# A change to a kernel

A Trainium2 kernel in Tile. Each change is traced through the code before it is run; then its result is given, and at the end why.

## The inputs

From the reference program:

~~~python
D_MODEL = 1024
BATCH = 1
SEQ = 256
DEPTH = 2
N_MIXERS = 2
N_HEADS = 16
HEAD_DIM = 64
ATTN_WIDTH = N_HEADS * HEAD_DIM
FOX_BLOCK = 128
FOX_IN = 4 * ATTN_WIDTH + N_HEADS
NSA_GROUPS = 4
NSA_REP = N_HEADS // NSA_GROUPS
KV_WIDTH = NSA_GROUPS * HEAD_DIM
CMP_LEN = 32
CMP_STRIDE = 16
CMP_HIDDEN = 256
SEL_LEN = 64
N_SELECT = 8
SEL_QCHUNK = 32
WINDOW = 512
WIN_BLOCK = 128
N_BRANCH = 3
NSA_IN = 2 * ATTN_WIDTH + 6 * KV_WIDTH + N_BRANCH * N_HEADS
ROPE_THETA = 500000.0
ROPE_DIM = HEAD_DIM // 4
NORM_EPS = 1e-6
NEG = -1e30
FORCE = 1e6
N_FOX = (DEPTH + 1) // 2
N_NSA = DEPTH // 2
DEPTH_2 = 1
N_HEADS_2 = D_MODEL // HEAD_DIM
N_SB_HEADS = N_HEADS_2 // 2
N_DIL_HEADS = N_HEADS_2 - N_SB_HEADS
SB_WIDTH = N_SB_HEADS * HEAD_DIM
DIL_WIDTH = N_DIL_HEADS * HEAD_DIM
MIX_WIDTH = SB_WIDTH + DIL_WIDTH
IN_WIDTH = 3 * SB_WIDTH + 3 * DIL_WIDTH
DILATED_PATTERNS = ((128, 1), (512, 4), (2048, 16))
Q_BLOCK = 128
D_FF = ((8 * D_MODEL + 3 * 256 - 1) // (3 * 256)) * 256
def setup_inputs(seed=0):
    out = dict(first_inputs(seed))
    for name, value in second_inputs(seed + 1).items():
        if name != "x":
            out[name + "_2"] = value
    for name, value in third_inputs(seed + 2).items():
        if name != "x":
            out[name + "_3"] = value
    return out
def setup_inputs(seed=0):
    import zlib
    import numpy as np
    out = dict(_drawn_inputs(seed))
    spreads = {}
    factors = {'nsa_pe_k': 8.0,
     'ln1_g_2': 2.707,
     'ln1_b_2': 2.738,
     'b_ada_3': 8.0,
     'norm_mix_g_3': 8.0,
     'pool_scale_3': 8.0,
     'norm_ffn_g_3': 34.53,
     'norm_final_g_3': 9.214}
    for name, (base, spread) in spreads.items():
        noise = np.random.default_rng([zlib.crc32(name.encode()), seed]).standard_normal(out[name].shape)
        drawn = base * np.exp(spread * noise) if base else spread * noise
        out[name] = __import__('jax').numpy.asarray(drawn.astype(out[name].dtype))
    for name, factor in factors.items():
        out[name] = (out[name] * factor).astype(out[name].dtype)
    return out
~~~

## The kernel

This version passes the check below. Parts that the changes do not touch are left out, as marked.

~~~python
import math
from contextlib import ExitStack
import numpy as np
import concourse.bass as bass
import concourse.tile as tile
from concourse import mybir
F32 = mybir.dt.float32
F32R = mybir.dt.float32r
BF = mybir.dt.bfloat16
I32 = mybir.dt.int32
U32 = mybir.dt.uint32
AF = mybir.ActivationFunctionType
OP = mybir.AluOpType
PSUM = bass.MemoryType.PSUM
P = 128
D = 1024
S = 256
NH = 16
HD = 64
BIG = 1e30
MIXED = {"fox_qk": [("fox_qk", 0), ("fox_qk", 1), ("fox_z", 0), ("fox_qk", 2), ("fox_qk", 3), ("fox_z", 1), ("fox_qk", 4),
                    ("fox_qk", 5), ("fox_z", 2), ("fox_qk", 6), ("fox_qk", 7), ("fox_z", 3)],
         "nsa_q": [("nsa_q", 0), ("nsa_ck1", 0), ("nsa_ck1", 1), ("nsa_cv1", 0), ("nsa_cv1", 1), ("nsa_z", 0),
                   ("nsa_q", 1), ("nsa_z", 1), ("nsa_q", 2), ("nsa_z", 2), ("nsa_q", 3), ("nsa_z", 3)]}
R_FOX, R_NSA, R_M2, R_M3 = 0.4, 4, 0.55, 0.4
R_TAIL = 0.7
R_PEER, TOK, OHCOST, EVCOST = 0.43, 4, 2.1, 1.0
SB = (3, 3, 3, 3, 2)
NORM_ON = ("vector", "gpsimd", "gpsimd", None, "vector")
# ... lines 30 to 36 stand in the diff
        w.reshape(k // P, P, m // P, P).transpose(2, 1, 0, 3).reshape(m // P, P, k))
def n_chunks(w):
    k, m = w.shape
    n = m // 512
    return np.ascontiguousarray(
        w.reshape(4, 2, P, n, 512).transpose(3, 0, 2, 1, 4).reshape(n * 4, P, D))
def pad_cols(w, m):
    return np.concatenate([w, np.zeros((w.shape[0], m - w.shape[1]), w.dtype)], axis=1)
def vec(v):
    return np.ascontiguousarray(v.reshape(-1, P).T)
def constants():
    c = {}
    c["ident"] = np.eye(P, dtype=np.float32)
    i = np.arange(P)
    tri = np.where(i[None, :] > i[:, None], np.float32(BIG), np.float32(0))
    c["causal"] = np.concatenate([tri, np.zeros((P, P), np.float32), tri], axis=1)
    c["sel"] = -np.tile(np.eye(32, NH, dtype=np.float32), (4, 1)) * (np.arange(P) < 96)[:, None].astype(np.float32)
    half = HD // 8
    inv = np.power(np.float32(500000.0), -np.arange(half, dtype=np.float32) * np.float32(2.0 / (2 * half))).astype(np.float32)
    def rope(pos):
        ang = (pos.astype(np.float32)[:, None] * inv[None, :]).astype(np.float32)
        co, si = np.cos(ang).astype(np.float32).T, np.sin(ang).astype(np.float32).T
        n = len(pos)
        ct, st_ = np.ones((HD, n), np.float32), np.zeros((HD, n), np.float32)
        ct[:half], ct[half:2 * half] = co, co
        st_[:half], st_[half:2 * half] = -si, si
        return np.concatenate([ct, ct]), np.concatenate([st_, st_])
    c["ropeC"], c["ropeS"] = rope(np.arange(S))
    c["cmpC"], c["cmpS"] = rope(np.arange(16) * 16 + 31)
    end = np.arange(16) * 16 + 31
    ok = (end[None, :] <= np.arange(S)[:, None]) & (np.arange(16) < 15)[None, :]
    ok = ok.reshape(2, P, 16).transpose(1, 0, 2)
    c["cmask"] = np.where(ok, 0, BIG).astype(np.float32).reshape(P, 32)
    c["cok"] = ok.astype(np.float32).reshape(P, 32)
    c["sbmask"] = np.where(i[:, None] >= i[None, :], np.float32(-BIG), np.float32(0))
    c["ntri"] = np.where(i[:, None] >= i[None, :], np.float32(-1), np.float32(0))
    c["head64"] = np.kron(np.eye(2, dtype=np.float32), np.full((HD, HD), 1.0 / HD, np.float32))
    dist = np.arange(S)[:, None] - np.arange(S)[None, :]
    mult = ((dist <= 128).astype(np.float64) + ((dist % 4 == 0) & (dist <= 512)) + ((dist % 16 == 0) & (dist <= 2048)))
    mult = np.where(dist >= 0, mult, 0)
    slopes = np.exp2(-8.0 * (np.arange(8) + 1.0) / 8)
    with np.errstate(divide="ignore"):
        dil = np.where(mult > 0, slopes[:, None, None] * dist - np.log(mult), BIG).astype(np.float32)
    c["dil"] = np.concatenate([dil[:, :P, :P], dil[:, P:, :]], axis=2).transpose(1, 0, 2)
    cnt = np.stack([np.minimum(np.arange(S) + 1, wd) for wd in (2, 4, 8, 16)]).astype(np.float32)
    c["invcnt"] = np.broadcast_to((np.float32(1) / cnt).reshape(1, 4, S), (P, 4, S))
    c["evenrow"] = ((np.arange(P) // 16) % 2 == 0).astype(np.float32)[:, None]
    c["oddrow"] = ((np.arange(P) // 16) % 2 == 1).astype(np.float32)[:, None]
    return c
CONSTS = {"sel": NH, "causal": 384, "ropeC": 256, "ropeS": 256, "cmpC": 16, "cmpS": 16,
          "cmask": 32, "cok": 32, "evenrow": 1, "oddrow": 1, "sbmask": 128, "ntri": 128, "head64": 128}
ALPHA = 2.0 ** 0.25
VECS = ["g0", "g1", "gf", "gm", "ln1g", "ln1b", "ln2g", "ln2b", "nm3", "nf3", "psc"]
def layout(inp):
    a = {k: np.asarray(v) for k, v in inp.items()}
    o = {}
    o["xT"] = np.ascontiguousarray(a["x"][0].T.reshape(8, P, S).transpose(1, 0, 2))
    w = a["fox_w_in"][0]
    o["fox_f"] = t_chunks(pad_cols(w[:, 3072:3088], P))
    qk = np.stack([w[:, :1024].reshape(D, 8, P), w[:, 1024:2048].reshape(D, 8, P)], axis=2)
    o["fox_qk"] = t_chunks(qk.reshape(D, 2048))
    o["fox_v"] = n_chunks(w[:, 2048:3072])
    o["fox_z"] = t_chunks(w[:, 3088:4112])
    o["fox_o"] = t_chunks(a["fox_w_out"][0])
    w = a["nsa_w_in"][0]
    heads = [h for gp in range(2) for r in range(4) for h in (8 * gp + r, 8 * gp + 4 + r)]
    hc = np.concatenate([np.arange(h * HD, h * HD + HD) for h in heads])
    kv = [w[:, 1024 + 256 * i:1280 + 256 * i] for i in range(6)]
    o["nsa_c"] = t_chunks(np.concatenate([kv[0], kv[1]], axis=1))
    o["nsa_k"] = t_chunks(np.concatenate([kv[2], kv[4]], axis=1))
    o["nsa_v"] = n_chunks(np.concatenate([kv[3], kv[5]], axis=1))
    o["nsa_g"] = t_chunks(pad_cols(w[:, 2560:2608], P))
    o["nsa_q"] = t_chunks(w[:, :1024][:, hc])
    o["nsa_z"] = t_chunks(w[:, 2608:3632][:, hc])
    o["nsa_o"] = t_chunks(a["nsa_w_out"][0][hc])
    for n in "kv":
        w1 = a[f"nsa_w_c{n}1"][0]
        o[f"nsa_c{n}1"] = np.ascontiguousarray(
            w1.reshape(4, 4, P, 256).transpose(0, 2, 1, 3).reshape(4, P, D))
        pe = a[f"nsa_pe_{n}"][0].T
# ... lines 117 to 125 left out
    o["b2_qk"] = t_chunks(np.concatenate(ab, axis=1))
    o["b2_v"] = n_chunks(np.concatenate([w[:, 1024:1536], w[:, 2560:3072]], axis=1))
    o["b2_o"] = t_chunks(a["w_out_2"][0])
# ... lines 129 to 131 left out
    o["b2_ffn"] = np.ascontiguousarray(np.concatenate([gu, dn], axis=1).reshape(66, P, D))
# ... lines 133 to 168 left out
class Weights:
# ... lines 170 to 184 left out
    def split(self, n):
        nc = self.nc
        while self.np < n and self.ns < len(self.order):
# ... lines 188 to 197 left out
            nc.scalar.copy(hi, r)
# ... lines 199 to 218 left out
def program(tc, A, out, upto=99):
    nc = tc.nc
    ctx = ExitStack()
    with ctx:
# ... lines 223 to 243 left out
        for n in ("fox_f", "fox_v", "fox_qk", "fox_o", "nsa_c", "nsa_k", "nsa_g", "nsa_v", "nsa_q", "nsa_o", "b2_v", "b2_qk", "b2_o", "b2_ffn", "b3_v", "b3_qk", "b3_u",
                  "b3_g", "b3_br", "b3_o", "pq", "pu", "pv"):
            idx = range(A[n].shape[0])
            if n == "b2_ffn":
# ... lines 248 to 251 left out
            if n in ADA:
                w = [t for i, t in enumerate(w) for t in ([t, (A["ada"][next(mods)], ada)] if i in ADA[n] else [t])]
# ... lines 254 to 288 left out
        def split(dst, kt, t):
            nc.scalar.copy(dst[0][:, kt, :], t)
# ... lines 291 to 356 left out
                nc.scalar.activation(l, p, AF.Ln, bias=eps5, scale=1.0 / D)
                r = ph.tile([P, S], F32, name="rstd")
                nc.scalar.activation(r, l, AF.Exp, scale=-0.5)
                return r
        def cols(r):
            c = cst.tile([P, 2], F32, name="rcol")
            for tb in range(2):
                p = ps.tile([P, P], F32, name="o")
                nc.tensor.transpose(p, r[:, tb * P:(tb + 1) * P], ident)
                nc.vector.tensor_copy(c[:, tb:tb + 1], p[:, 0:1])
            return c
        def mm3(o, w, x, start, stop):
            (wh, wl), (xh, xl) = w, x
            nc.tensor.matmul(o, wh, xh, start=start, stop=False)
            nc.tensor.matmul(o, wh, xl, start=False, stop=False)
            nc.tensor.matmul(o, wl, xh, start=False, stop=stop)
        def proj(n, x, evac, K=8, step=2, banks=("pj",), solo=0, late=0):
            todo = list(range(late)) + list(range(late, n - solo, 2)) + list(range(n - solo, n)) + [n]
            held = []
            for i, c0 in enumerate(todo[:-1]):
                m = todo[i + 1] - c0
                p = ps.tile([P, 2, S], F32, name=banks[i % len(banks)])
                def mm(kt, j, wh, wl, p=p):
                    s = slice(kt * P, kt * P + P)
                    mm3(p[:, j, :], (wh[:, s], wl[:, s]), (x[0][:, kt, :], x[1][:, kt, :]), kt == 0, kt == K - 1)
                for j in range(m):
                    w = W.next()
                    for kt in range(K - (c0 < late)):
                        mm(kt, j, *w)
                        if kt % step == step - 1:
                            yield
                if c0 < late:
                    held.append((c0, p, m, mm, w))
                    if c0 < late - 1:
                        continue
                    for h in held:
                        h[3](K - 1, 0, *h[4])
                        evac(*h[:3])
                else:
                    evac(c0, p, m)
                yield
        def proj_nat(n, x, evac, banks=("pj",)):
            for c in range(n):
                pp = [ps.tile([P, 512], F32, name=banks[c % len(banks)]) for _ in range(2)]
                for t in range(4):
                    wh, wl = W.next()
                    for k in range(2):
                        kt = 2 * t + k
                        s = slice(k * 512, k * 512 + 512)
                        for tb in range(2):
                            q = slice(tb * P, tb * P + P)
                            st, sp = kt == 0, kt == 7
                            nc.tensor.matmul(pp[tb], x[0][:, kt, q], wh[:, s], start=st, stop=False)
                            nc.tensor.matmul(pp[tb], x[0][:, kt, q], wl[:, s], start=False, stop=False)
                            nc.tensor.matmul(pp[tb], x[1][:, kt, q], wh[:, s], start=False, stop=sp)
                        yield
                for tb in range(2):
                    evac(c, tb, pp[tb])
                yield
        def sigmoid_(e, z):
            nc.scalar.activation(e, z, AF.Exp, scale=-1.0)
            nc.scalar.activation(e, e, AF.Ln, bias=1.0)
            nc.scalar.activation(e, e, AF.Exp, scale=-1.0)
        cnt = {"qk": 0}
        stacks = {}
        low = {"of": None}
        HALF = (slice(0, 64), slice(64, 128))
        def lows(n, *shape):
            r = [ph.tile([P, 2, *shape], F32R, name=f"low{i}") for i in range(n)]
            for t in r:
                nc.gpsimd.memset(t.bitcast(F32), 0.0)
            return r
        def stack(rows, cols):
            if low["of"] != i_blk:
                low.update(of=i_blk, n=lows(SB[i_blk], S))
            r = ph.tile([P, 2, S], F32R, name="str", bufs=SB[i_blk])
            c = ph.tile([P, 2, S], F32R, name="stc", bufs=SB[i_blk])
            cl = low["n"].pop(0)
            low["n"].append(cl)
            for e in range(2):
# ... lines 437 to 445 stand in the diff
            r = r[:, rows * P:rows * P + P]
            nc.tensor.matmul(o, r, cols(c), start=start, stop=False, skip_group_check=skip)
            nc.tensor.matmul(o, r, cols(cl), start=False, stop=stop, skip_group_check=skip)
        def attn_scores(bias_mm, bias, st2, e):
            s = ps.tile([P, 512], F32, name="s")
            for qb in range(2):
                mm_stack(s[:, qb * S:qb * S + S], st2, e, qb, lambda x: x, bias_mm is None or qb == 0, bias_mm is None, bias_mm is not None)
            if bias_mm is not None:
                nc.tensor.matmul(s, bias_mm[0], bias_mm[1][:, None, :].to_broadcast([P, 2, S]), start=False, stop=True,
                                 skip_group_check=True)
            return softmax((s[:, 0:P], s[:, S:2 * S]), bias)
        def softmax(s, bias):
            sm = wk.tile([P, 384], F32, name="sm")
            st = wk.tile([P, 6], F32, name="st")
            for qb, (o, n) in enumerate(((0, 128), (128, 256))):
                nc.vector.tensor_tensor_reduce(
                    out=sm[:, o:o + n], in0=s[qb], in1=bias[:, o:o + n], op0=OP.add, op1=OP.min,
                    scale=1.0, scalar=3e38, accum_out=st[:, qb:qb + 1])
            pe = wk.tile([P, 384], F32, name="pe")
            for qb, (o, n) in enumerate(((0, 128), (128, 256))):
                nc.scalar.activation(pe[:, o:o + n], sm[:, o:o + n], AF.Exp, bias=st[:, qb:qb + 1],
                                     scale=-1.0, accum_out=st[:, 2 + qb:3 + qb])
            nc.vector.reciprocal(st[:, 4:6], st[:, 2:4])
            return pe, st
        def attn_norm(pe, st, gate=None):
            pn = wk.tile([P, 384], F32, name="pn")
            for qb, (o, n) in enumerate(((0, 128), (128, 256))):
                getattr(nc, NORM_ON[i_blk]).tensor_scalar(pn[:, o:o + n], pe[:, o:o + n], st[:, 4 + qb:5 + qb],
                                                1.0 if gate is None else gate[qb], op0=OP.mult, op1=OP.mult)
            return pn
        def attn_transpose(pn, copy=nc.vector.tensor_copy):
            p = ps.tile([P, 384], F32, name="t")
            nc.tensor.transpose(p[:, 0:128], pn[:, 0:128], ident)
            nc.tensor.transpose(p[:, 128:256], pn[:, 128:256], ident)
            nc.tensor.transpose(p[:, 256:384], pn[:, 256:384], ident)
            pt = wk.tile([P, 384], F32, name="ptw")
            copy(pt, p)
            return pt
        CP = (nc.vector.tensor_copy, nc.scalar.copy)
        def attn_av(o, pt, v, start=True, stop=True):
            nc.tensor.matmul(o, v(0), pt[:, 0:256], start=start, stop=False)
            nc.tensor.matmul(o[:, 128:256], v(1), pt[:, 256:384], start=False, stop=stop)
        def values(dst, c, p, r):
            hi, lo = (t[:, c[0], c[1]] for t in dst)
            nc.scalar.mul(hi, p, r)
            nc.vector.scalar_tensor_tensor(lo, p, r, hi.bitcast(F32), op0=OP.mult, op1=OP.subtract)
        def probs(pt, h, src):
            if h % 2 == 0:
                pt[h // 2] = [ph.tile([P, 2, 384], F32R, name=n, bufs=2) for n in ("pth", "ptl")]
            hi, lo = (t[:, h % 2, :] for t in pt[h // 2])
            nc.scalar.copy(hi, src)
            nc.vector.tensor_tensor(lo, src, hi.bitcast(F32), op=OP.subtract)
        def transposed(pn):
            p = ps.tile([P, 384], F32, name="t")
            for i in range(3):
                nc.tensor.transpose(p[:, i * P:i * P + P], pn[:, i * P:i * P + P], ident)
            return p
        def pair_av(pt, v, c):
            o = ps.tile([P, 2, S], F32, name="o")
            hi, lo = pt
            for kb in range(2):
                q = slice(0, S) if kb == 0 else slice(S, S + P)
                vh, vl = (t[:, kb, c] for t in v)
                for i, (w, x) in enumerate(((vh, hi), (vl, hi), (vh, lo))):
                    nc.tensor.matmul(o[:, :, kb * P:], w, x[:, :, q], start=kb == 0 and i == 0, stop=kb == 1 and i == 2)
            return o
        def resid(nxt):
            def f(c0, p, m):
                for j in range(m):
                    nc.vector.tensor_tensor(xT[:, c0 + j, :], p[:, j, :], xT[:, c0 + j, :], op=OP.add)
                    nxt.add(c0 + j)
            return f
        def gated(og, c, po, sz):
            t = wk.tile([P, S], F32, name="sp")
            nc.vector.tensor_tensor(t, po, sz[:, c, :], op=OP.mult)
            split(og, c, t)
        def gated_pair(og, c, o, sz):
            t = wk.tile([P, S], F32, name="sp")
            for e, a in enumerate(HALF):
                nc.vector.tensor_tensor(t[a], o[a, e, :], sz[a, c, :], op=OP.mult)
# ... lines 526 to 551 left out
        def fox(st1):
# ... lines 553 to 557 left out
            def stats():
# ... lines 559 to 570 left out
                rc = cols(rstd)
# ... lines 572 to 644 left out
        def nsa(st1):
# ... lines 646 to 653 left out
            rc = cols(rstd)
# ... lines 655 to 692 left out
            def blocks():
                his = ph.tile([P, 2, 1040], F32R, name="zh", tag="bufA")
                los = ph.tile([P, 2, 1040], F32R, name="zl", tag="bufB")
                for ab in range(2):
# ... lines 697 to 703 left out
                    nc.scalar.copy(hi, t)
# ... lines 705 to 755 left out
            def key_stacks():
                k2 = ph.tile([P, 2, 2, 2, S], F32R, name="k2")
                kl = [ph.tile([P, 2, 2, S], F32R, name="kl", tag=t) for t in ("Z", "kl")]
                for e in range(2):
                    a, b = HALF[e], HALF[1 - e]
                    nc.scalar.copy(k2[a, e], KK[a])
                    nc.scalar.copy(k2[b, e], KK[a])
# ... lines 763 to 765 left out
            def q_evac(c0, p, m):
# ... lines 767 to 772 left out
                for c in range(c0, c0 + 2):
                    for e in range(2):
                        a, b = HALF[e], HALF[1 - e]
                        nc.scalar.copy(q2[a, c - c0, e, :], q[a, c - c0, :])
# ... lines 777 to 907 left out
        def mixer2(st1):
# ... lines 909 to 922 left out
            rc = cols(rstd)
# ... lines 924 to 937 left out
            def finish(c, po):
                o = ph.tile([P, S], F32, name="fo", bufs=2)
                for e, a in enumerate(HALF):
                    nc.scalar.copy(o[a], po[a, e, :])
# ... lines 942 to 999 left out
        def ffn2(st1):
# ... lines 1001 to 1019 left out
            def evac(f):
                def e(c0, p, m):
# ... lines 1022 to 1028 left out
                    nc.scalar.copy(ah, t)
# ... lines 1030 to 1058 left out
        def mixer3(st1):
# ... lines 1060 to 1070 left out
            def v_evac(c, tb, p):
                nc.scalar.copy(vN[:, tb, :], p)
            qk = {}
            def qk_evac(c0, p, m):
                c = c0 // 2
                x = ph.tile([P, 2, S], F32, name="rx", bufs=2)
                nc.scalar.copy(x, p)
# ... lines 1078 to 1082 left out
            def u_evac(c0, p, m):
                nc.scalar.copy(u[:, c0:c0 + 2, :], p)
            pp = (ph.tile([P, 4, S], F32R, name="pph"), ph.tile([P, 4, S], F32R, name="ppl"))
            def pooled():
# ... lines 1087 to 1098 left out
                for g in range(0, 4, 2):
# ... lines 1100 to 1102 left out
                    for j in range(2):
                        t = wk.tile([P, S], F32, name="sp")
                        nc.scalar.mul(t, p[:, j, :], V["psc"][:, g + j:g + j + 1])
                        nc.scalar.copy(pp[0][:, g + j, :], t)
                        nc.vector.tensor_tensor(pp[1][:, g + j, :], t, pp[0][:, g + j, :].bitcast(F32), op=OP.subtract)
            oa = (ph.tile([P, 4, S], F32R, name="oah"), ph.tile([P, 4, S], F32R, name="oal"))
            def attn():
                st, po = {}, {}
                for i in range(11):
# ... lines 1112 to 1122 left out
                    if 2 <= i <= 9:
# ... lines 1124 to 1128 left out
                        if h % 2 == 1:
                            nc.scalar.copy(oa[0][:, c, :], po[c])
# ... lines 1131 to 1164 left out
        def peer(hx, ph, hp):
# ... lines 1166 to 1205 left out
            def q_evac(h):
                def f(c0, p, m):
                    q = qs[h % 2]
                    nc.scalar.copy(q, p)
                return f
            def scores(h):
# ... lines 1212 to 1218 left out
                nc.scalar.copy(s, sp)
# ... lines 1220 to 1228 left out
            def routing():
# ... lines 1230 to 1282 left out
                for n, src in (("i1T", lambda b: ij[:, b, 0, :]), ("i2T", lambda b: ij[:, b, 1, :]), ("gT", lambda b: g[:, b, :])):
# ... lines 1284 to 1287 left out
                    for i in range(3 if n == "gT" else 1):
                        d = ph.tile([P, S], BF, name=f"{n}{i}")
                        nc.scalar.copy(d, r)
# ... lines 1291 to 1312 left out
            def combine():
# ... lines 1314 to 1338 left out
                for t0 in range(0, S, 4):
# ... lines 1340 to 1349 left out
                    for i in range(2):
# ... lines 1351 to 1355 left out
                        if m < hi:
                            av = a[i][:, m - lo:64, t0:t0 + 4].rearrange("p n t -> p t n")
                            nc.scalar.copy(av, p[:, :, m:hi])
# ... lines 1359 to 1366 left out
            def load(n):
                src = a[n // 64][:, n % 64, :]
                ah, al = wp[:, n % 3, 0, :], wp[:, n % 3, 1, :]
                nc.scalar.copy(ah, src)
# ... lines 1371 to 1393 left out
        def token_major():
            xN = hxp.tile([P, 2, D], F32, name="hxh")
            for tb in range(2):
                for h in range(2):
# ... lines 1398 to 1400 left out
                    nc.scalar.copy(xN[:, tb, h * 512:h * 512 + 512], p)
            gf = [xT[:, 4 * i:4 * i + 4, :].rearrange("p a b -> p (a b)") for i in range(2)]
            for h in range(2):
# ... lines 1404 to 1407 left out
                nc.scalar.copy(gf[0][:, h * 512:h * 512 + 512], p)
# ... lines 1409 to 1490 left out
~~~

## The check

Each version is built for the chip and then run in the instruction-level simulator with its race detector on. The run must end, and the outputs must be finite and agree with the reference within bounds. A version can fail by a data race, a semaphore race, a deadlock, NaN or inf, wrong values, a read of memory that it has not written, or a refusal by the build. The simulator fills memory that was never written with NaN and refuses most reads of bytes that still belong to an earlier tile. Tile gives a tile its slot at its first write; tiles of one tag take their slots in the order in which the code first writes them, while other ready work may be reordered; a deadlock over slots is found when the kernel is built. The race detector takes semaphore waits and drains, with what follows from them, as order. Queue order serves between TensorE's matmuls and transposes, except in the row-tile case below; on another engine it does not order a compute instruction's write after an earlier compute instruction's read, whatever the distance. It also counts as data races, when nothing orders them, two engines on one PSUM bank and 32-partition quadrant, reads included; two matmuls from different row tiles of one tiling mode into one bank and quadrant; and two Pool instructions in which different Q7 cores both read or both write the same 16 partitions, the cores being counted from each operand's start partition. A wait on an engine's compute instruction covers its earlier compute instructions. Most reads of SBUF or PSUM bytes last written under another tensor's name are refused, padding included.

## Change 1, to the kernel above

~~~diff
--- before.py
+++ after.py
@@ -30,7 +30,7 @@
 LATE_O, LATE_M2, LATE_M3 = 2, 3, 2
 LAST = 2
 WARM, B_RMS, B_LAYER = 12, 3, 2
-ADA = {"b2_v": range(2, 8), "b2_qk": range(16), "b2_ffn": {*range(7, 64, 3), *range(8, 50, 6)}}
+ADA = {"b2_qk": range(8, 16, 2), "b2_o": range(8), "b2_ffn": [i for i in range(60) if i % 5 in (1, 3, 4)]}
 def t_chunks(w):
     k, m = w.shape
     return np.ascontiguousarray(
@@ -437,9 +437,9 @@
                 a, b = HALF[e], HALF[1 - e]
                 nc.scalar.copy(r[a, e, :], rows[a])
                 nc.scalar.copy(c[a, e, :], cols[a])
+                nc.gpsimd.tensor_copy(c[b, e, :], cols[a])
                 nc.vector.tensor_tensor(r[b, e, :], rows[a], r[a, e, :].bitcast(F32), op=OP.subtract)
                 nc.vector.tensor_tensor(cl[a, e, :], cols[a], c[a, e, :].bitcast(F32), op=OP.subtract)
-                nc.scalar.copy(c[b, e, :], cols[a])
             return r, c, cl
         def mm_stack(o, st, e, rows, cols, start, stop, skip=False):
             r, c, cl = (t[:, e, :] for t in st)
~~~

### Trace

1. The diff, in order.
 - Hunk 1 rewrites `ADA`, which places the `A["ada"]` chunks in the weight order. The `b2_v` entries go, `b2_qk` thins out, `b2_o` is new and `b2_ffn` changes.
 - Hunk 2, in `stack`: `c[b, e, :]` is written by `nc.gpsimd.tensor_copy` instead of `nc.scalar.copy`, and three lines earlier. It touches tag `stc`, tile [128, 2, 256] F32R, on 64 partitions.

2. Is the `ADA` count kept?
 - Before: `b2_v` 6, `b2_qk` 16, `range(7,64,3)` 19 and `range(8,50,6)` 7. The last two are disjoint (residues 1 and 2 modulo 3), so the total is 48.
 - After: `range(8,16,2)` gives 4 and `range(8)` gives 8. Residues 1, 3, 4 modulo 5 below 60 give 36. The total is again 48.
 - `b2_qk` has 2048/128 = 16 chunks and `b2_o` has 8. The last `b2_ffn` index is 59, earlier than the old 61, so every `next(mods)` is drawn and none lands later than before.

3. Can an ada chunk between the `b2_o` chunks starve the weights that `proj` holds?
 - `held.append((c0, p, m, mm, w))` keeps up to `LATE_M2` = 3 weights, if `b2_o` uses that count.
 - A split slot taken by an ada chunk would stretch the span from three entries to five or six.
 - The loop `while self.np < n and self.ns < len(self.order)` uses two counters, which fits ada entries that advance `ns` without yielding a prepared pair.
 - The body of `split`, the pool depth and the `ada` callback are left out, so this remains possible, with nothing printed to make it fail.

4. Hunk 2, who writes what.
 - Trip e=0: a = 0:64, b = 64:128. ACT writes `r[a]` and `c[a]`, Pool writes `c[64:128, 0]` from `cols[0:64]`, and DVE writes `r[b]` and `cl[a]`.
 - Trip e=1: the halves swap, and Pool reads 64:128 and writes 0:64.
 - All of `c` is still written before `mm_stack` reads it. DVE's subtraction reads `c[a]`, which ACT still writes. The values stay the high part, so no number should change.

5. Is the operand legal for Pool?
 - The Trainium skill's PSUM page says GpSimd cannot touch PSUM. `c` comes from `ph`, used for SBUF tiles.
 - `cols` comes from callers that are left out. In `mixer3`, `nc.scalar.copy(x, p)` moves the projection into an SBUF tile `rx` first.
 - The `fox` and `mixer2` callers are not printed, so a PSUM operand there can be neither shown nor excluded.

6. Do the new copies meet other writers and readers of the same bytes?
 - A reused `stc` slot must wait for the matmuls that read the old tile, and those had waited for the old Pool copy.
 - Each half of `c` has the same channel-to-core mapping on every call. Byte dependencies close here.

7. Which Q7 cores do they use?
 - The detector counts cores from each operand's start partition and objects when different cores of two unordered Pool instructions both read or both write the same 16 partitions.
 - For e=0 the output starts at 64, so core 0 writes 64–79, core 1 writes 80–95, and core 3 writes 112–127.
 - For e=1 the input starts at 64, so core 0 reads 64–79.
 - The two copies of one call do not meet: reads are 0–63 then 64–127, writes 64–127 then 0–63.

8. What full-width Pool work stands beside them?
 - On a block's first call, `lows` issues `nc.gpsimd.memset(t.bitcast(F32), 0.0)` on 128 partitions, where core 4 writes 64–79. The e=0 copy follows on Pool, with core 0 writing 64–79.
 - Is there a wait between them? The copy depends on the producer of `cols` and on the `stc` slot. The memset touches only `low` tiles. The wait on it belongs to DVE's write of `cl[a]`, after the new copy in code.
 - The Trainium skill's GPSIMD page says consecutive Pool instructions are not a barrier between cores, so queue order does not close it.

9. A second place: `NORM_ON` gives "gpsimd" for blocks 1 and 2.
 - If block 2 is `mixer2` and calls `stack`, `attn_norm` reads `pe` on 128 partitions, with core 4 on 64–79. The e=1 copy for a later head reads 64–79 with core 0. These too touch unrelated tiles.
 - The old ACT copy had no such pairing.

10. Weighed: the ada counts close, while the held weights and the `cols` memory rest on missing lines. The printed fault is the half-width Pool copy beside the full-width memset, with different cores on partitions 64–127 and no printed dependency ordering them. A data race is the likelier forecast. A pass remains possible if an unseen wait on Pool separates them.

Verdict before the run: it fails with a data race (chance of passing: 40 in 100).

### Result

The version passed the check. It also gave the right result on a Trainium2 chip.

## Why change 1 passed

A near version was refused by the build:

~~~text
ValueError: only gpsimd can initiate dmas that cast (dtypes that differ, or float32r to float32r), but attempted to cast in_=AP(tensor=Tile(name='stc_488', shape=VecI64([128, 2, 256]), dtype=dt.float32r, base_partition=0, manual_sbuf_range=None, manual_base_name=None, donated_from=None), offset=0, ap=[[512, 64], [1, 256]], const_val=None, runtime_checks=(), dep_tracking_offset=None) to out=AP(tensor=Tile(name='stc_488', shape=VecI64([128, 2, 256]), dtype=dt.float32r, base_partition=0, manual_sbuf_range=None, manual_base_name=None, donated_from=None), offset=32768, ap=[[512, 64], [1, 256]], const_val=None, runtime_checks=(), dep_tracking_offset=None)
  line 217, in drain: for _ in g:
[cut]
~~~

From that version to this one:

~~~diff
--- before.py
+++ after.py
@@ -438,5 +438,5 @@
                 nc.scalar.copy(r[a, e, :], rows[a])
                 nc.scalar.copy(c[a, e, :], cols[a])
-                nc.scalar.dma_start(c[b, e, :], c[a, e, :])
+                nc.gpsimd.tensor_copy(c[b, e, :], cols[a])
                 nc.vector.tensor_tensor(r[b, e, :], rows[a], r[a, e, :].bitcast(F32), op=OP.subtract)
                 nc.vector.tensor_tensor(cl[a, e, :], cols[a], c[a, e, :].bitcast(F32), op=OP.subtract)
~~~

The new line could most easily break as a Pool compute instruction: `nc.gpsimd.tensor_copy(c[b, e, :], cols[a])` covers 64 partitions, shifts them by 64, and in every trip has one operand starting at 64 (the output for e=0, the input for e=1), beside full-width Pool work such as the memset in `lows`. The simulator passed, so its detector found no unordered conflict. Which wait separates them is not printed. Likely Tile emits it, since no semaphore in the printed code is written by hand.

The values hold. `c[b]` meets `r[b]`, the low part of `rows`, so a small difference in Pool's rounding counts only at second order. The sensitive term keeps its pair: `c[a]` and `cl[a]` both stem from the unchanged ACT copy.

In the near version the same bytes were filled by `nc.scalar.dma_start(c[b, e, :], c[a, e, :])`. The message's rule decides it: only gpsimd may start a DMA that casts, and float32r to float32r counts as a cast. The tile named is `stc_488`, offset 0 to 32768, that is partition 64 at 512 elements a row. The Trainium skill's DMA page says the same. A `tensor_copy` is no DMA, so the rule does not reach it. The chip run was right too.

The trace in hindsight. Steps 8 to 10 went wrong. They set `nc.gpsimd.memset(t.bitcast(F32), 0.0)` and the `attn_norm` reads beside the half-width copy, and took "no printed dependency" for "unordered". The core counts are right and the hazard is real on trn2, but Tile writes the waits, so the absence of a hand-written one proves nothing. The printed code showed this: no `wait_ge` or `then_inc` appears in it. Step 8's doubt was sound; its use as a finding was not.

Step 2 claims that no ada chunk lands later. The total of 48 is right, but before the change 6 + 16 = 22 chunks stood ahead of `b2_o`, and now only 4; the first 46 land later, the 47th stays at 58, and only the last, 59 against 61, lands earlier.

Step 4 kept "the high part" without testing Pool's rounding; the pairing in `mm_stack` closes it. Step 1 miscounts the move: the copy of `c[b, e, :]` passes two lines, the two `tensor_tensor` calls, not three.

To carry over. When a copy in a Tile kernel moves to Pool, count the Q7 cores per operand, but do not read a missing hand-written wait as a missing order. When a DMA replaces a copy of float32r tiles, check that gpsimd starts it.
